# A change to a kernel

A Trainium2 kernel in raw Bass. Each change is traced through the code before it is run; then its result is given, and at the end why.

## The inputs

From the reference program:

~~~python
D_MODEL = 1024
BATCH = 1
SEQ = 512
DEPTH = 1
GLA_HEADS = 4
GLA_DK = 128
GLA_DV = 128
GLA_RANK = 16
GLA_TAU = 16.0
GLA_CHUNK = 64
CONV_CH = D_MODEL // 2
CONV_K = 3
SWA_Q_HEADS = 8
SWA_KV_HEADS = 2
SWA_HEAD_DIM = 64
SWA_WINDOW = 128
D_FF = 2816
FFN_CONV_K = 3
N_BRANCH = 3
EPS = 1e-6
MIX_SIZES = (
    GLA_HEADS * GLA_DK,
    GLA_HEADS * GLA_DK,
    GLA_HEADS * GLA_DV,
    GLA_HEADS * GLA_DV,
    GLA_RANK,
    CONV_CH,
    CONV_CH,
    CONV_CH,
    SWA_Q_HEADS * SWA_HEAD_DIM,
    SWA_KV_HEADS * SWA_HEAD_DIM,
    SWA_KV_HEADS * SWA_HEAD_DIM,
    N_BRANCH * D_MODEL,
)
D_IN_TOTAL = sum(MIX_SIZES)
N_META = 16
D_MIX = 2 * D_MODEL
HG_WIDTH = D_MIX // 2
HG_DK = 128
HG_HEADS = HG_WIDTH // 128
HG_DV = HG_WIDTH // HG_HEADS
HG_KEY = HG_HEADS * HG_DK
HG_CHUNK = 16
M2_WIDTH = D_MIX - HG_WIDTH
M2_HEADDIM = 64
M2_HEADS = M2_WIDTH // M2_HEADDIM
M2_STATE = 128
M2_GROUPS = 2
M2_HPG = M2_HEADS // M2_GROUPS
M2_GN = M2_GROUPS * M2_STATE
M2_CONV = 4
def setup_inputs(seed=0):
    out = dict(first_inputs(seed))
    for name, value in second_inputs(seed + 1).items():
        if name != "x":
            out[name + "_2"] = value
    return out
def setup_inputs(seed=0):
    import zlib
    import numpy as np
    out = dict(_drawn_inputs(seed))
    spreads = {}
    factors = {'gla_b_alpha': 8.0,
     'gla_norm_g': 7.108,
     'swa_sinks': 8.0,
     'g_ffn': 3.373,
     'hg_lb_logits_2': 8.0,
     'hg_norm_w_2': 3.248,
     'm2_conv_b_2': 3.42,
     'm2_d_2': 2.761,
     'ffn_conv_b_2': 4.798}
    for name, (base, spread) in spreads.items():
        noise = np.random.default_rng([zlib.crc32(name.encode()), seed]).standard_normal(out[name].shape)
        drawn = base * np.exp(spread * noise) if base else spread * noise
        out[name] = jnp.asarray(drawn.astype(out[name].dtype))
    for name, factor in factors.items():
        out[name] = (out[name] * factor).astype(out[name].dtype)
    return out
~~~

## The kernel

This version passes the check below. Parts that the changes do not touch are left out, as marked.

~~~python
from contextlib import ExitStack
import numpy as np
import concourse.bass as bass
from concourse import mybir
ALU = mybir.AluOpType
ACT = mybir.ActivationFunctionType
AXX = mybir.AxisListType.X
F32 = mybir.dt.float32
F32R = mybir.dt.float32r
I32 = mybir.dt.int32
P = 128
D = 1024
KD = D // P
SEQ = 512
META = 16
T2 = META + SEQ
BLK = 128
NBLK = SEQ // BLK
BANK = 512
EPS = 1e-6
GLA_H, GLA_C, GLA_RANK, GLA_TAU = 4, 64, 16, 16.0
SWA_G, SWA_T, SWA_HD, SWA_W = 2, 4, 64, 128
CONV_T = 4
FF = 2816
FT = FF // P
HG_H, HG_C, HG_S = 8, 32, 16
M2_T, M2_H, M2_G, M2_P = 8, 16, 2, 64
SUB = BLK // HG_C
USED = META - 4
UNIT = 128
PER = 8
RAW = 3
SPL = 3
AHEAD = SPL - 1
def plan():
    groups = []
    def full(kind, n, matrix, col, op="u", k=KD, k0=0):
        groups.append((kind, n, [(matrix, k0 + i, col, op, i) for i in range(k)]))
# ... lines 39 to 91 left out
NG = len(GROUPS)
FIRST_UNIT = [0]
for _g in GROUPS:
    FIRST_UNIT.append(FIRST_UNIT[-1] + len(_g[2]))
UNITS = [u for g in GROUPS for u in g[2]]
SLABS = -(-len(UNITS) // PER)
GROUP_OF = {(k, i): n for n, (k, i, _) in enumerate(GROUPS)}
ENDS = sorted({FIRST_UNIT[g + 1] - 1 for g in range(NG)}
              | {min(PER * (s + 1), len(UNITS)) - 1 for s in range(SLABS)})
END_NO = {u: n + 1 for n, u in enumerate(ENDS)}
def group_end(g):
    return END_NO[FIRST_UNIT[g + 1] - 1]
def slab_end(s):
    return END_NO[min(PER * (s + 1), len(UNITS)) - 1]
SLOTS1, SLOTS2 = 3, 2
def slot_of(g):
    return g % SLOTS1 if g < FIRST2 else SLOTS1 + (g - FIRST2) % SLOTS2
TURN = []
# ... lines 110 to 114 left out
def columns(g):
    kind = GROUPS[g][0]
    if g < FIRST2 or kind == "down2":
        return META, T2
    return (USED, T2) if kind in ("oh", "om", "up2") else (0, T2)
def base_of(g):
    n = columns(g)[1] - columns(g)[0]
    if g < FIRST2:
        return slot_of(g) * BANK
    first = 2 * BANK * (slot_of(g) - SLOTS1)
    return first if n <= BANK else first + BANK - n // 2
def halves(n):
    return [(0, n)] if n <= BANK else [(0, n // 2), (n // 2, n)]
SSM_SUM = 6 * BANK - T2 // 2
PCOL, NPAR = {}, 0
# ... lines 130 to 136 left out
    after = {g: [] for g in range(NG)}
    def put(kind, idx, *what):
        after[GROUP_OF[(kind, idx)]].extend(what)
# ... lines 140 to 155 left out
        after[g].sort(key=lambda s: s[0] == "prep")
# ... lines 157 to 187 left out
STEPS = schedule()
NORMS = ["g_mix", "g_ffn", "norm1", "norm2", "final"]
TILE_NO = {}
# ... lines 191 to 203 left out
BOTH = ("gr", "hg", "hf", "hq", "up", "up2", "mx", "mb", "mc", "mz")
PART_NO = {g: n + 1 for n, g in enumerate(g for g in range(NG) if GROUPS[g][0] in BOTH)}
def m2_channel(kind, i):
    return i + {"mx": 0, "mb": M2_T, "mc": M2_T + M2_G}[kind]
def norm_columns(which):
    return {"norm2": (USED, T2)}.get(which, (META, T2))
def program(nc, weights, xT, metaT, params, consts, cmask, w_alpha, outT):
    with ExitStack() as ctx:
        def sb(name, shape, dt=F32, scope=ctx):
            return scope.enter_context(nc.sbuf_tensor(name, shape, dt))
        def sem(name):
            return ctx.enter_context(nc.semaphore(name))
        ps = ctx.enter_context(nc.psum_tensor("ps", [P, 8, BANK], F32))
# ... lines 217 to 235 left out
        def pc(name, i=0, rows=P):
            return par[0:rows, PCOL[name] + i:PCOL[name] + i + 1]
        def carve(arena):
            at = [0]
            def take(*shape, at_=None):
                n = int(np.prod(shape))
                a = at[0] if at_ is None else at_
                at[0] = max(at[0], a + n)
                v = arena[:, a:a + n]
                if len(shape) == 2:
                    v = v.rearrange("p (a b) -> p a b", b=shape[1])
                if len(shape) == 3:
                    v = v.rearrange("p (a b c) -> p a b c", b=shape[1], c=shape[2])
                return v
# ... lines 250 to 271 left out
        take, at = carve(arena1[:, :])
# ... lines 273 to 295 left out
        take, at = carve(arena2[:, :])
# ... lines 297 to 300 left out
        KC = take(NBLK, (SUB + 1) * BLK)
# ... lines 302 to 315 left out
        cv = take(2, T2, at_=8 * T2)
        m_cols = take(2, NBLK, M2_H, at_=10 * T2)
        m_colm = take(2, M2_H, at_=10 * T2 + 2 * NBLK * M2_H)
        m_a = take(1, at_=10 * T2 + 2 * NBLK * M2_H + 2 * M2_H)
        m_al = take(2, NBLK, at_=10 * T2 + 2 * NBLK * M2_H + 2 * M2_H + 8)
        m_dte = take(2, NBLK, at_=10 * T2 + 2 * NBLK * M2_H + 2 * M2_H + 24)
        m_dec = take(2, NBLK, at_=10 * T2 + 2 * NBLK * M2_H + 2 * M2_H + 32)
        m_dtm = take(2, at_=10 * T2 + 2 * NBLK * M2_H + 2 * M2_H + 40)
        o2 = 12 * T2
        m_y = take(M2_T, T2, at_=o2)
        o2 += M2_T * T2
        m_bt = take(2, NBLK, P, at_=o2)
        m_btm = take(2, P, at_=o2 + 8 * P)
        m_cb = take(2, NBLK, BLK, at_=o2 + 10 * P)
        m_cbm = take(2, META, at_=o2 + 18 * P)
        o2 += 18 * P + 2 * META
        m_x = take(2, T2, at_=o2)
        o2 += 2 * T2
        m_er = take(2, T2, at_=o2)
        o2 += 2 * T2
        m_at = take(2, NBLK, BLK, at_=o2)
        m_atm = take(2, META, at_=o2 + 8 * BLK)
        o2 += 8 * BLK + 2 * META
        m_xt = take(3, NBLK, P, at_=o2)
        m_xtm = take(3, P, at_=o2 + 12 * P)
        o2 += 15 * P
        m_st = take(NBLK, P, at_=11 * T2)
        assert max(o2, hg_end) <= N3, (o2, hg_end, N3)
        par_in, meta_in, alpha_in = sem("par_in"), sem("meta_in"), sem("alpha_in")
        x_in = [sem(f"x_in{i}") for i in range(KD // 2)]
        w_in = [sem(f"w_in{i}") for i in range(RAW)]
        w_hi_ok, w_lo_ok, unit_end = sem("w_hi_ok"), sem("w_lo_ok"), sem("unit_end")
        acc_free = [sem(f"acc_free{i}") for i in range(SLOTS1 + SLOTS2)]
        dve_chain, act_chain, zeroed = sem("dve_chain"), sem("act_chain"), sem("zeroed")
        sq_ok, sq_added, sum_ok, rstd_ok = sem("sq_ok"), sem("sq_added"), sem("sum_ok"), sem("rstd_ok")
        sq2_ok, sq2_added, meta_sq, meta_sum = sem("sq2_ok"), sem("sq2_added"), sem("meta_sq"), sem("meta_sum")
        first_rstd, scaled_sum = sem("first_rstd"), sem("scaled_sum")
        u_full, u_hi_ok, u_lo_ok = sem("u_full"), sem("u_hi_ok"), sem("u_lo_ok")
        out_ok, out_done = sem("out_ok"), sem("out_done")
        tile_lo = sem("tile_lo")
        act_part, silu_ok, f_ok = sem("act_part"), sem("silu_ok"), sem("f_ok")
        negb_ok, lbd_ok, lbe_ok, lb_ok = sem("negb_ok"), sem("lbd_ok"), sem("lbe_ok"), sem("lb_ok")
        pa_ok, sp_ok, cum_ok, exp_ok, ready = (sem(x) for x in ("pa_ok", "sp_ok", "cum_ok", "exp_ok", "ready"))
        st_a, st_b, st_c, st_d = sem("st_a"), sem("st_b"), sem("st_c"), sem("st_d")
        attn_ok, tok_ok, state_ok, o_ok, r_ok = (sem(x) for x in ("attn_ok", "tok_ok", "state_ok", "o_ok", "r_ok"))
        sw_s, sw_m, sw_e, sw_p, sw_t, sw_pt, sw_o = (sem(f"swa_{x}") for x in
                                                     ("scores", "max", "exp", "prob", "turned", "probT", "out"))
        sv_t, sv_ok, sw_hi, sw_lo = sem("sv_turned"), sem("sv_ok"), sem("swa_hi"), sem("swa_lo")
        ssm_sem = {x: sem("ssm_" + x) for x in
                   ("a0", "dt", "cum", "turned", "cols", "bct", "bt", "cb", "x", "A", "row", "diff", "exp", "alast",
                    "dte", "xt", "attn", "ce", "B", "state", "C", "y", "sq", "sum", "r", "n")}
        block = ctx.enter_context(nc.Block())
        def acc(g, rows=P):
            c0, c1 = columns(g)
            return pf[0:rows, base_of(g):base_of(g) + c1 - c0]
        def product_done(eng, g):
            eng.wait_ge(unit_end, group_end(g))
        def evacuated(eng, g):
            eng.wait_ge(acc_free[slot_of(g)], TURN[g] + 1)
        def sums(which):
            c0, c1 = norm_columns(which)
            first = 7 * BANK if c1 - c0 <= BANK else 7 * BANK - (c1 - c0) // 2
            return first, c1 - c0
        def residual_ready(eng, which, k):
            if which == "g_mix":
                eng.wait_ge(x_in[k // 2], 16)
            else:
                evacuated(eng, GROUP_OF[({"g_ffn": "wo", "norm1": "down", "norm2": "om", "final": "down2"}[which], k)])
        def main(v):
            return v[:, META:T2].rearrange("p (b t) -> p b t", t=BLK)
        @block.sync
        def _(sp):
# ... lines 388 to 391 left out
            for s in range(SLABS):
                if s >= RAW:
                    sp.wait_ge(w_lo_ok, s - RAW + 1)
                n = min(PER, len(UNITS) - PER * s) * UNIT
                sp.dma_start(w_raw[:, s % RAW, 0:n], weights[s, :, 0:n]).then_inc(w_in[s % RAW], 16)
                if s == 0:
# ... lines 398 to 407 left out
        def _(pool):
            for s in range(SLABS):
                n = min(PER, len(UNITS) - PER * s) * UNIT
                pool.wait_ge(w_hi_ok, s + 1)
                nc.gpsimd.tensor_tensor(w_lo[:, s % SPL, 0:n], w_raw[:, s % RAW, 0:n], w_hi[:, s % SPL, 0:n],
                                        ALU.subtract).then_inc(w_lo_ok, 1)
        @block.tensor
        def _(pe):
            def mm(out, lhsT, rhs, start=True, stop=True):
                return nc.tensor.matmul(out, lhsT, rhs, start=start, stop=stop)
            def turn(out, x):
                k = x.shape[0]
                return nc.tensor.transpose(out, x, ident[0:k, 0:k])
# ... lines 421 to 463 left out
            def norm(which):
                first, n = sums(which)
                pe.wait_ge(zeroed, 1)
                pe.wait_ge(sq_added, (KD - 1) * (NORMS.index(which) + 1))
                for a, b in halves(n):
                    last = mm(pf[:, first + a:first + b], ones[:, :], r_bc[:, a:b])
                if which == "norm1":
                    pe.wait_ge(meta_sum, 1)
                    mm(ps[:, 5, 0:META], ones[:, :], ffn[:, 4, 0:META])
                    pe.wait_ge(sq2_added, KD - 1)
                    last = mm(ps[:, 6, :], ones[:, :], ffn[:, 0, :])
                last.then_inc(sum_ok, 1)
            def prep(n):
                if n < GLA_H:
                    if n == 0:
                        evacuated(pe, GROUP_OF[("ga", 0)])
                        pe.wait_ge(alpha_in, 16)
                    else:
                        pe.wait_ge(sp_ok, n)
                    mm(ps[:, 7, :], wal[0:GLA_RANK, n * P:(n + 1) * P], ga_sb[0:GLA_RANK, :]).then_inc(pa_ok, 1)
# ... lines 484 to 514 left out
            def head_b(n):
                gla = n < GLA_H
                kt, vt = (g_ktok, g_vtok) if gla else (h_ktok, h_vtok)
                pe.wait_ge(tok_ok, n + 1)
                pe.wait_ge(attn_ok, n + 1)
                if not gla:
                    mm(ps[:, 7, 272:400], h_ktm[0:META, :], h_vtm[0:META, :])
                for b in range(NBLK - 1):
                    last = mm(ps[:, 4, b * BLK:(b + 1) * BLK], kt[:, b, :], vt[:, b, :])
                last.then_inc(st_b, 1)
# ... lines 525 to 537 left out
            def head_d(n):
                gla = n < GLA_H
                pe.wait_ge(o_ok, n + 1)
                last = mm(ps[:, 6, :], ones[:, :], g_osq if gla else h_osq[:, META:T2])
                if not gla:
                    last = mm(ps[:, 7, 416:432], ones[:, :], h_osq[:, 0:META])
                last.then_inc(st_d, 1)
            def swa_v():
                evacuated(pe, GROUP_OF[("sv", 0)])
                for b in range(NBLK):
                    last = turn(ps[:, 4, b * P:(b + 1) * P], s_vf[:, b * P:(b + 1) * P])
                last.then_inc(sv_t, 1)
# ... lines 550 to 564 left out
            def swa_b(n):
                b = n // SWA_G
                pe.wait_ge(sw_p, n + 1)
                if n:
                    pe.wait_ge(sw_pt, n)
                for t in range(SWA_T):
                    for j in range(1 if b == 0 else 0, 2):
                        col = 6 * BANK + 256 * t + BLK * j
                        last = turn(pf[:, col:col + BLK], s_P[:, t, j * BLK:(j + 1) * BLK])
                last.then_inc(sw_t, 1)
            def swa_c(n):
                b, g = n // SWA_G, n % SWA_G
                lo = slice(SWA_HD * g, SWA_HD * (g + 1))
                pe.wait_ge(sw_pt, n + 1)
                if n:
                    pe.wait_ge(sw_lo, n)
                for t in range(SWA_T):
                    js = range(1 if b == 0 else 0, 2)
                    for j in js:
                        last = mm(ps[lo, 3, t * BLK:(t + 1) * BLK], s_vtok[:, b - 1 + j, lo], s_PT[:, t, j, :],
                                  start=(j == js[0]), stop=(j == 1))
                last.then_inc(sw_o, 1)
            S = ssm_sem
            def ssm_dt():
                pe.wait_ge(S["cum"], 1)
                pe.wait_ge(r_ok, GLA_H + HG_H)
                for i, v in enumerate((ac_t, dt_t)):
                    for b in range(NBLK):
                        turn(ps[:, 7, 64 * i + 16 * b:64 * i + 16 * b + 16],
                             v[0:M2_H, META + b * BLK:META + (b + 1) * BLK])
                    last = turn(ps[0:META, 7, 128 + 16 * i:144 + 16 * i], v[0:M2_H, 0:META])
                last.then_inc(S["turned"], 1)
            def ssm_bc(g):
                pe.wait_ge(S["x"], 2 * M2_G if g else 2 * M2_G)
                pe.wait_ge(S["cols"], 1)
                if g:
                    pe.wait_ge(S["bt"], g)
                    pe.wait_ge(S["cb"], g)
                for b in range(NBLK):
                    cols = slice(META + b * BLK, META + (b + 1) * BLK)
                    turn(ps[:, 4, b * P:(b + 1) * P], m_bc[:, g, cols])
                    mm(ps[:, 5, b * P:(b + 1) * P], m_bc[:, g, cols], m_bc[:, 2 + g, cols])
                turn(ps[0:META, 7, 0:128], m_bc[:, g, 0:META])
                mm(ps[0:META, 7, 128:144], m_bc[:, g, 0:META], m_bc[:, 2 + g, 0:META]).then_inc(S["bct"], 1)
            def ssm_a(t):
# ... lines 610 to 613 left out
                else:
                    pe.wait_ge(S["y"], t)
                    pe.wait_ge(S["state"], t)
                for i in range(2):
                    pick = ident[0:M2_H, 2 * t + i:2 * t + i + 1].broadcast_to((M2_H, P))
# ... lines 619 to 623 left out
            def ssm_b(t):
                g = t // 4
                pe.wait_ge(S["xt"], t + 1)
                mm(ps[:, 7, 160:288], m_btm[0:META, g, :], m_xtm[0:META, 2, :])
                for b in range(NBLK - 1):
                    last = mm(ps[:, 6, b * P:(b + 1) * P], m_bt[:, g, b, :], m_xt[:, 2, b, :])
                last.then_inc(S["B"], 1)
            def ssm_c(t):
                pe.wait_ge(S["state"], t + 1)
                pe.wait_ge(S["attn"], t + 1)
                for i in range(2):
                    rows = slice(M2_P * i, M2_P * (i + 1))
                    for b in range(NBLK):
                        out = ps[rows, 4, b * P:(b + 1) * P]
                        mm(out, m_xt[:, 1, b, rows], m_at[:, i, b, :], stop=False)
                        mm(out, m_st[:, b, rows], m_er[:, i, META + b * BLK:META + (b + 1) * BLK], start=False)
                    last = mm(ps[rows, 7, 288:304], m_xtm[0:META, 1, rows], m_atm[0:META, i, :])
                last.then_inc(S["C"], 1)
            def ssm_sum(t):
                pe.wait_ge(S["sq"], t + 1)
                if t == 0:
                    pe.wait_ge(S["state"], M2_T)
                if t == 4:
                    pe.wait_ge(S["r"], 1)
                for a, b in halves(T2):
                    last = mm(pf[:, SSM_SUM + a:SSM_SUM + b], ones[:, :], cv[:, t % 2, a:b],
                              start=(t % 4 == 0), stop=(t % 4 == 3))
                last.then_inc(S["sum"], 1)
            stages = {"norm": norm, "group": group, "prep": prep, "head_a": head_a, "head_b": head_b,
                      "head_c": head_c, "head_d": head_d, "swa_v": lambda _: swa_v(), "swa_a": swa_a,
# ... lines 654 to 659 left out
        def _(act):
            chain = [0]
            table = [None]
            def f(out, in_, func, **k):
                if func in (ACT.Tanh, ACT.Sigmoid, ACT.Silu):
                    table[0] = func
                return nc.scalar.activation(out, in_, func, **k)
            def exp_ln():
                if table[0] != "exp_ln":
                    nc.scalar.preload_act_table_set("natural_log_exp_and_others")
                    table[0] = "exp_ln"
            def link(ins):
                chain[0] += 1
                ins.then_inc(act_chain, 1)
                act.wait_ge(act_chain, chain[0])
            split = [0]
            def split_weights(g):
                until = min(SLABS, (FIRST_UNIT[g + 1] - 1) // PER + AHEAD + 1)
                for s in range(split[0], until):
                    n = min(PER, len(UNITS) - PER * s) * UNIT
                    act.wait_ge(w_in[s % RAW], 16 * (s // RAW + 1))
                    if s >= SPL:
                        act.wait_ge(unit_end, slab_end(s - SPL))
                    f(w_hi[:, s % SPL, 0:n], w_raw[:, s % RAW, 0:n], ACT.Copy).then_inc(w_hi_ok, 1)
                split[0] = max(split[0], until)
            conv_no = [0]
            def group(g):
# ... lines 687 to 693 left out
                if kind == "ga":
                    f(ga_sb[0:GLA_RANK, :], x[0:GLA_RANK, :], ACT.Copy).then_inc(free, 1)
                elif kind == "gq":
                    if i:
                        act.wait_ge(ready, i)
                    f(qf1, x, ACT.Copy, scale=float(P) ** -0.5).then_inc(free, 1)
                elif kind == "gk":
                    f(kf1, x, ACT.Copy).then_inc(free, 1)
                elif kind in ("gv", "hi"):
                    n = i if kind == "gv" else GLA_H + i
                    if i:
                        act.wait_ge(st_a, n)
                    f(vf1 if kind == "gv" else vf2, x, ACT.Copy).then_inc(free, 1)
                elif kind in ("gr", "hg"):
                    gate = (g_gate if kind == "gr" else h_gate)[:, i % 2, :]
                    if i >= 2:
                        act.wait_ge(tile_lo, TILE_NO[("y" if kind == "gr" else "v", i - 2)])
                    f(gate, x, ACT.Tanh, scale=0.5).then_inc(act_part, 1)
                elif kind in ("hf", "hq"):
                    act.wait_ge(ready, GLA_H + max(i - 1, 0))
                    if i == 0:
                        act.wait_ge(lb_ok, 1)
                    f((f2 if kind == "hf" else q2)[i % 2], x, ACT.Tanh, scale=0.5).then_inc(act_part, 1)
                elif kind == "sk":
                    act.wait_ge(ready, GLA_H)
                    f(s_k, x, ACT.Copy).then_inc(free, 1)
                elif kind == "sv":
                    f(s_vf, x, ACT.Copy).then_inc(free, 1)
                elif kind == "sq":
                    f(s_q[:, i, :], x, ACT.Copy, scale=float(SWA_HD) ** -0.5).then_inc(free, 1)
                elif kind == "cc":
                    if i == 0:
                        act.wait_ge(tile_lo, TILE_NO[("y", GLA_H - 1)])
                    else:
                        evacuated(act, GROUP_OF[("cx", i - 1)])
                    f(c_c, x, ACT.Copy).then_inc(free, 1)
                elif kind == "gate":
                    m, br = i
# ... lines 732 to 737 left out
                elif kind in ("up", "up2"):
# ... lines 739 to 744 left out
                    if kind == "up":
                        f(dst, x, ACT.Identity, scale=pc("fconv", 3 * c + 2)).then_inc(act_part, 1)
                    else:
                        f(dst, x[:, META - USED:], ACT.Identity, scale=pc("fconv2", 3 * c + 2),
                          bias=pc("fconvb2", c)).then_inc(act_part, 1)
                    if half:
                        evacuated(act, g - 1)
                        f(ffn[:, 4 + j % 2, :], ffn[:, (j % 2) * 2, :], ACT.Silu).then_inc(silu_ok, 1)
                elif kind == "dt":
# ... lines 754 to 758 left out
                    link(f(sp1[0:M2_H, :], y, ACT.Abs, bias=b))
                    f(dt_t[0:M2_H, :], y, ACT.Relu, bias=b).then_inc(free, 1)
                    link(f(sp1[0:M2_H, :], sp1[0:M2_H, :], ACT.Exp, scale=-1.0))
                    f(sp1[0:M2_H, :], sp1[0:M2_H, :], ACT.Ln, bias=ones[0:M2_H, 0:1]).then_inc(ssm_sem["dt"], 1)
                elif kind in ("mb", "mc", "mx"):
                    c = m2_channel(kind, i)
# ... lines 765 to 770 left out
                    evacuated(act, g)
                    f(cv[:, 1, :], cv[:, 0, :], ACT.Tanh, scale=0.5).then_inc(silu_ok, 1)
                elif kind == "mz":
                    if i >= 2:
                        act.wait_ge(ssm_sem["sum"], i - 1)
                    else:
                        act.wait_ge(ssm_sem["x"], 2 * M2_G + M2_T)
                    f(cv[:, i % 2, :], x, ACT.Tanh, scale=0.5).then_inc(act_part, 1)
            def root(out, x, n):
                link(f(out, x, ACT.Ln, scale=1.0 / n, bias=pc("eps")))
                return f(out, out, ACT.Exp, scale=-0.5)
# ... lines 782 to 799 left out
            def norm(which):
# ... lines 801 to 809 left out
                if which == "norm1":
# ... lines 811 to 814 left out
                    link(f(r_bc[:, META:T2], t, ACT.Ln, scale=1.0 / D, bias=pc("eps")))
                    f(r_bc[:, :], r_bc[:, :], ACT.Exp, scale=-0.5).then_inc(rstd_ok, 1)
                    c0, n = 0, T2
                else:
                    root(r_bc[:, 0:n], pf[:, first:first + n], D).then_inc(rstd_ok, 1)
                if which != "final":
                    for k in range(KD):
                        act.wait_ge(u_full, KD * i + k + 1)
                        f(u_hi[:, k, c0:c1], full[:, k % 2, 0:n], ACT.Copy).then_inc(u_hi_ok, 1)
            def bounds(_):
                act.wait_ge(lbd_ok, 1)
                f(lb, lb, ACT.Exp).then_inc(lbe_ok, 1)
            def prep(n):
                exp_ln()
                if n < GLA_H:
# ... lines 830 to 835 left out
                    f(gt1, gt1, ACT.Ln, bias=ones[:, 0:1])
                    f(gt2, x, ACT.Relu, scale=-1.0, bias=negb[:, n:n + 1]).then_inc(sp_ok, 1)
                    act.wait_ge(cum_ok, n + 1)
                    s = 1.0 / GLA_TAU
                    f(ge[:, 0, :], ge[:, 0, :], ACT.Exp, scale=-s)
                    f(ge[:, 1, :], ge[:, 1, :], ACT.Exp, scale=s)
                    f(ge[:, 2, :], ge[:, 2, :], ACT.Exp, scale=s)
                    f(ge[:, 3, :], gcum, ACT.Exp, scale=-s).then_inc(exp_ok, 1)
                else:
                    act.wait_ge(f_ok, n - GLA_H + 1)
# ... lines 846 to 848 left out
                    f(e2[:, 1, :], bc2, ACT.Exp, scale=-1.0)
                    f(h_mid, h_mid, ACT.Exp).then_inc(exp_ok, 1)
            def head_a(n):
                act.wait_ge(st_a, n + 1)
                gla = n < GLA_H
                f(g_ktok if gla else h_ktok, ps[:, 5, :].rearrange("p (b t) -> p b t", t=BLK), ACT.Copy)
                last = f(g_vtok if gla else h_vtok, ps[:, 6, :].rearrange("p (b t) -> p b t", t=BLK), ACT.Copy)
                if not gla:
                    act.wait_ge(attn_ok, n + 1)
                    f(h_ktm[0:META, :], ps[0:META, 7, 16:144], ACT.Copy)
                    last = f(h_vtm[0:META, :], ps[0:META, 7, 144:272], ACT.Copy)
                last.then_inc(tok_ok, 1)
# ... lines 861 to 874 left out
            def head_d(n):
                exp_ln()
                act.wait_ge(st_d, n + 1)
                if n < GLA_H:
                    last = root(g_or, ps[:, 6, :], P)
                else:
                    f(h_or[:, META:T2], ps[:, 6, :], ACT.Ln, scale=1.0 / P, bias=pc("eps"))
                    link(f(h_or[:, 0:META], ps[:, 7, 416:432], ACT.Ln, scale=1.0 / P, bias=pc("eps")))
                    last = f(h_or, h_or, ACT.Exp, scale=-0.5)
                last.then_inc(r_ok, 1)
            def swa_v(_):
                act.wait_ge(sv_t, 1)
                f(s_vtok, ps[:, 4, :].rearrange("p (b t) -> p b t", t=P), ACT.Copy).then_inc(sv_ok, 1)
            def swa_a(n):
                c0 = SWA_W if n < SWA_G else 0
                act.wait_ge(sw_m, n + 1)
                if n:
                    act.wait_ge(sw_t, n)
                else:
                    act.wait_ge(st_c, GLA_H)
                for t in range(SWA_T):
                    f(s_P[:, t, c0:], s_L[:, t, c0:], ACT.Exp, bias=s_small[:, 1, t:t + 1],
                      accum_out=s_small[:, 3, t:t + 1])
                f(s_small[:, 4, :], s_small[:, 2, :], ACT.Exp).then_inc(sw_e, 1)
            def swa_b(n):
                act.wait_ge(sw_t, n + 1)
                j = 1 if n < SWA_G else 0
                if n:
                    act.wait_ge(sw_o, n)
                f(s_PT[:, :, j:, :], pf[:, 6 * BANK:8 * BANK].rearrange("p (t j c) -> p t j c", j=2, c=BLK)[:, :, j:, :],
                  ACT.Copy).then_inc(sw_pt, 1)
            S = ssm_sem
            def ssm_dt(_):
                act.wait_ge(S["turned"], 1)
                f(m_cols, ps[:, 7, 0:128].rearrange("p (a b h) -> p a b h", a=2, b=NBLK), ACT.Copy)
                f(m_colm[0:META], ps[0:META, 7, 128:160].rearrange("p (a h) -> p a h", a=2), ACT.Copy)\
                    .then_inc(S["cols"], 1)
            def ssm_bc(g):
                act.wait_ge(S["bct"], g + 1)
                if g == 0:
                    act.wait_ge(tile_lo, TILE_NO[("v", HG_H - 1)])
                f(m_bt[:, g], ps[:, 4, :].rearrange("p (b t) -> p b t", t=P), ACT.Copy)
                act.wait_ge(S["cb"], g + 1)
                f(m_btm[0:META, g, :], ps[0:META, 7, 0:128], ACT.Copy).then_inc(S["bt"], 1)
            def ssm_a(t):
                act.wait_ge(S["A"], t + 1)
                for i in range(2):
                    f(m_er[:, i, META:T2], ps[:, 4 + i, :], ACT.Exp)
                    ends = ps[:, 4 + i, :].rearrange("p (b t) -> p b t", t=BLK)[:, :, BLK - 1]
                    f(m_al[:, i, :], ends, ACT.Copy)
                    last = f(m_dec[:, i, :], ends, ACT.Exp)
                last.then_inc(S["row"], 1)
                act.wait_ge(S["diff"], t + 1)
                f(m_at, m_at, ACT.Exp)
                f(m_atm[0:META], m_atm[0:META], ACT.Exp)
                f(m_dte, m_dte, ACT.Exp)
                f(m_dtm[0:META, :], m_dtm[0:META, :], ACT.Exp).then_inc(S["exp"], 1)
            def ssm_norm(g):
                exp_ln()
                act.wait_ge(S["sum"], 4 * g + 4)
                act.wait_ge(S["C"], M2_T)
                root(m_er[:, g, :], pf[:, SSM_SUM:SSM_SUM + T2], SEQ).then_inc(S["r"], 1)
            stages = {"square": square, "norm": norm, "bounds": bounds, "group": group, "prep": prep, "head_a": head_a, "head_c": head_c,
                      "head_d": head_d, "swa_v": swa_v, "swa_a": swa_a, "swa_b": swa_b, "ssm_dt": ssm_dt,
                      "ssm_bc": ssm_bc, "ssm_a": ssm_a, "ssm_norm": ssm_norm}
            for kind, i in STEPS:
                if kind in stages:
                    nc.scalar.drain()
                    stages[kind](i)
        @block.vector
        def _(dve):
            chain = [0]
            V = nc.vector
            S = ssm_sem
            def link(ins):
                chain[0] += 1
                ins.then_inc(dve_chain, 1)
                dve.wait_ge(dve_chain, chain[0])
            def tt(out, a, b, op):
                return V.tensor_tensor(out, a, b, op)
            def mul(out, a, b):
                return V.tensor_tensor(out, a, b, ALU.mult)
            def half_mul(out, a, b):
                return V.scalar_tensor_tensor(out=out, in0=a, scalar=0.5, in1=b, op0=ALU.mult, op1=ALU.mult)
            def madd(out, a, s, b):
                return V.scalar_tensor_tensor(out=out, in0=a, scalar=s, in1=b, op0=ALU.mult, op1=ALU.add)
            def twice_silu(out, th, x):
                return V.scalar_tensor_tensor(out=out, in0=th, scalar=1.0, in1=x, op0=ALU.add, op1=ALU.mult)
            def parts(hi, lo, x):
                link(V.tensor_copy(hi, x))
                tt(lo, x, hi, ALU.subtract).then_inc(tile_lo, 1)
            def group(g):
                kind, i, _ = GROUPS[g]
                free = acc_free[slot_of(g)]
                x = acc(g)
                if kind in BOTH:
                    dve.wait_ge(act_part, PART_NO[g])
                elif kind in ("y", "wo", "down", "oh", "om", "down2", "cx", "cb"):
                    product_done(dve, g)
                if kind in ("gr", "hg"):
                    gate = (g_gate if kind == "gr" else h_gate)[:, i % 2, :]
                    twice_silu(gate, gate, x).then_inc(free, 1)
                elif kind == "hf":
                    V.tensor_scalar(f2[i % 2], f2[i % 2], lb1[:, i:i + 1], lb[:, i:i + 1], ALU.mult, ALU.add).then_inc(free, 1)
                    dve.wait_ge(free, TURN[g] + 1)
                    V.tensor_scalar(k2, f2[i % 2], -1.0, 1.0, ALU.mult, ALU.add).then_inc(f_ok, 1)
                elif kind == "hq":
                    twice_silu(q2[i % 2], q2[i % 2], x).then_inc(free, 1)
                elif kind == "cx":
# ... lines 984 to 987 left out
                    dve.wait_ge(free, TURN[g] + 1)
                    link(V.tensor_scalar(c_y, c_u[:, 2:], pc("conv", 3 * i + 2), None, ALU.mult))
                    link(madd(c_y, c_u[:, 1:SEQ + 1], pc("conv", 3 * i + 1), c_y))
                    link(madd(c_y, c_u[:, 0:SEQ], pc("conv", 3 * i), c_y))
# ... lines 992 to 1033 left out
                elif kind in ("mb", "mc", "mx"):
# ... lines 1035 to 1041 left out
                    link(twice_silu(out, cv[:, 1, :], dst))
                    V.tensor_scalar(out, out, 0.5, None, ALU.mult).then_inc(S["x"], 1)
                elif kind == "mz":
                    z = cv[:, i % 2, :]
                    twice_silu(z, z, x).then_inc(free, 1)
                    dve.wait_ge(free, TURN[g] + 1)
                    link(half_mul(m_y[:, i, :], m_y[:, i, :], z))
                    mul(z, m_y[:, i, :], m_y[:, i, :]).then_inc(S["sq"], 1)
            def square(which_k):
                which, k = which_k
# ... lines 1052 to 1084 left out
                def scaled(out, k, g, cols, r):
                    return V.scalar_tensor_tensor(out=out, in0=h_res[:, k, cols], scalar=g, in1=r,
                                                  op0=ALU.mult, op1=ALU.mult)
                def gain(k):
                    if two:
                        scaled(full[:, k % 2, 0:META], k, pc("norm1", k), slice(0, META), r_bc[:, 0:META])
                        return scaled(full[:, k % 2, META:T2], k, gain1[:, k:k + 1], slice(META, T2), r_bc[:, META:T2])
                    return scaled(full[:, k % 2, 0:n], k, pc(which, k), slice(c0, c1), r_bc[:, 0:n])
                def low(k):
                    dve.wait_ge(u_hi_ok, KD * i + k + 1)
                    tt(u_lo[:, k, c0:c1], full[:, k % 2, 0:n], u_hi[:, k, c0:c1], ALU.subtract)\
                        .then_inc(u_lo_ok, 1)
# ... lines 1097 to 1111 left out
            def bounds(_):
                a, b = PCOL["lb0"], PCOL["lb1"]
                tt(lb, par[:, b:b + HG_H], par[:, a:a + HG_H], ALU.subtract).then_inc(lbd_ok, 1)
                dve.wait_ge(lbe_ok, 1)
                link(V.tensor_scalar(lb, lb, 1.0, None, ALU.add))
                link(V.reciprocal(lb, lb))
                link(V.tensor_scalar(lb1, lb, -0.5, 0.5, ALU.mult, ALU.add))
                tt(lb, lb, lb1, ALU.add).then_inc(lb_ok, 1)
            def second_start(part):
                if part == 0:
                    for k in range(KD):
                        V.scalar_tensor_tensor(out=h_res[:, k, META:T2], in0=h_res[:, k, META:T2],
                                               scalar=pc("g_final", k), in1=e2[:, 0, META:T2],
                                               op0=ALU.mult, op1=ALU.mult)
                else:
                    V.memset(KC, 0.0)
                    V.memset(h_attn, 0.0)
                    V.memset(h_am, 0.0)
                    V.memset(h_step, 0.0)
                    V.memset(h_head, 0.0)
            def bc(v, n):
                return v.unsqueeze(len(v.shape)).broadcast_to(tuple(v.shape) + (n,))
            def prep(n):
                if n < GLA_H:
# ... lines 1136 to 1141 left out
                    tt(e[1], cum, bc(cum[:, :, GLA_C // 2 - 1], GLA_C), ALU.subtract)
                    tt(e[2], cum, bc(cum[:, :, GLA_C - 1], GLA_C), ALU.subtract).then_inc(cum_ok, 1)
                    dve.wait_ge(exp_ok, n + 1)
                    evacuated(dve, GROUP_OF[("gq", n)])
# ... lines 1146 to 1165 left out
                link(V.tensor_copy(h_mid, whole[:, :, HG_S - 1]))
                tt(whole[:, :, 0:HG_S], whole[:, :, 0:HG_S], bc(h_mid, HG_S), ALU.subtract).then_inc(cum_ok, 1)
                dve.wait_ge(exp_ok, n + 1)
                dve.wait_ge(st_c, n)
                kc = KC.rearrange("p b (c t) -> p b c t", t=BLK + HG_C)
                def sub(v):
                    return v[:, META:T2].rearrange("p (b c t) -> p b c t", c=SUB, t=HG_C)
                def four(v):
                    return v.rearrange("p (b c) -> p b c", c=SUB)
# ... lines 1175 to 1195 left out
            def head_a(n):
                gla = n < GLA_H
                dve.wait_ge(st_a, n + 1)
                m4 = msk[:, :].unsqueeze(1).broadcast_to((P, NBLK, BLK))
                last = V.copy_predicated(g_attn if gla else h_attn, m4,
                                         ps[:, 4, :].rearrange("p (b t) -> p b t", t=BLK))
                if not gla:
                    last = V.copy_predicated(h_am[0:META, :], msk[0:META, 0:META], ps[0:META, 7, 0:16])
                last.then_inc(attn_ok, 1)
# ... lines 1205 to 1218 left out
            def head_d(n):
                gla = n < GLA_H
                dve.wait_ge(r_ok, n + 1)
                i = n if gla else n - GLA_H
                o, r, gate = (g_o, g_or, g_gate) if gla else (h_o, h_or, h_gate)
                hi, lo = (y_hi, y_lo) if gla else (v_hi, v_lo)
                link(V.scalar_tensor_tensor(out=o, in0=o, scalar=pc("gla_norm" if gla else "hg_norm", i), in1=r,
                                            op0=ALU.mult, op1=ALU.mult))
                link(half_mul(o, o, gate[:, i % 2, :]))
                parts(hi[:, i, :], lo[:, i, :], o)
            def swa_a(n):
# ... lines 1230 to 1239 left out
                V.tensor_scalar(s_small[:, 1, :], s_small[:, 0, :], -1.0, None, ALU.mult)
                tt(s_small[:, 2, :], sink, s_small[:, 0, :], ALU.subtract).then_inc(sw_m, 1)
                dve.wait_ge(sw_e, n + 1)
                link(tt(s_small[:, 5, :], s_small[:, 3, :], s_small[:, 4, :], ALU.add))
                link(V.reciprocal(s_small[:, 5, :], s_small[:, 5, :]))
                mul(s_P[:, :, c0:], s_P[:, :, c0:], bc(s_small[:, 5, :], 256 - c0)).then_inc(sw_p, 1)
            def swa_c(n):
                b, g = n // SWA_G, n % SWA_G
                rows = slice(SWA_HD * g, SWA_HD * (g + 1))
                dve.wait_ge(sw_o, n + 1)
                x = ps[rows, 3, :].rearrange("p (t c) -> p t c", c=BLK)
                hi = y_hi[rows, 8:12, b * BLK:(b + 1) * BLK]
                link(V.tensor_copy(hi, x))
                tt(y_lo[rows, 8:12, b * BLK:(b + 1) * BLK], x, hi, ALU.subtract).then_inc(sw_lo, 1)
            def ssm_dt(_):
                V.memset(m_cb, 0.0)
                link(V.memset(m_cbm, 0.0))
            def ssm_bc(g):
                dve.wait_ge(S["bct"], g + 1)
                m4 = msk[:, :].unsqueeze(1).broadcast_to((P, NBLK, BLK))
                V.copy_predicated(m_cb[:, g], m4, ps[:, 5, :].rearrange("p (b t) -> p b t", t=BLK))
                V.copy_predicated(m_cbm[0:META, g, :], msk[0:META, 0:META], ps[0:META, 7, 128:144])\
                    .then_inc(S["cb"], 1)
            def ssm_a(t):
                g, h0 = t // 4, 2 * t
                rm = slice(0, META)
                dve.wait_ge(S["A"], t + 1)
                dve.wait_ge(S["cols"], 1)
                dve.wait_ge(S["row"], t + 1)
                for i in range(2):
                    for b in range(NBLK):
                        V.tensor_scalar(m_at[:, i, b, :], ps[:, 4 + i, b * BLK:(b + 1) * BLK],
                                        m_cols[:, 0, b, h0 + i:h0 + i + 1], 0.0, ALU.subtract, ALU.min)
                    V.tensor_scalar(m_atm[rm, i, :], ps[rm, 7, 16 * i:16 * i + 16], m_colm[rm, 0, h0 + i:h0 + i + 1],
                                    0.0, ALU.subtract, ALU.min)
                    tt(m_dtm[rm, i:i + 1], ps[rm, 7, 16 * i + 15:16 * i + 16], m_colm[rm, 0, h0 + i:h0 + i + 1],
                       ALU.subtract)
                tt(m_dte, m_al, m_cols[:, 0, :, h0:h0 + 2].rearrange("p b i -> p i b"), ALU.subtract)\
                    .then_inc(S["diff"], 1)
                for i in range(2):
                    mul(m_er[:, i, META:T2], m_er[:, i, META:T2], m_bc[:, 2 + g, META:T2])
                xt = ps[:, 6, :].rearrange("p (b i d) -> p b i d", b=NBLK, i=2)
                xtm = ps[rm, 7, 32:160].rearrange("p (i d) -> p i d", i=2)
                split = "p b (i d) -> p b i d"
                mul(m_xt[:, 1].rearrange(split, i=2), xt, bc(m_cols[:, 1, :, h0:h0 + 2], M2_P))
                mul(m_xtm[rm, 1, :].rearrange("p (i d) -> p i d", i=2), xtm, bc(m_colm[rm, 1, h0:h0 + 2], M2_P))
                dve.wait_ge(S["exp"], t + 1)
                mul(m_dte, m_dte, m_cols[:, 1, :, h0:h0 + 2].rearrange("p b i -> p i b"))
                link(mul(m_dtm[rm, :], m_dtm[rm, :], m_colm[rm, 1, h0:h0 + 2]))
                mul(m_xt[:, 2].rearrange(split, i=2), xt, bc(m_dte.rearrange("p i b -> p b i"), M2_P))
                mul(m_xtm[rm, 2, :].rearrange("p (i d) -> p i d", i=2), xtm, bc(m_dtm[rm, :], M2_P))\
                    .then_inc(S["xt"], 1)
                for i in range(2):
                    mul(m_at[:, i], m_at[:, i], m_cb[:, g])
                    last = mul(m_atm[rm, i, :], m_atm[rm, i, :], m_cbm[rm, g, :])
                last.then_inc(S["attn"], 1)
            def ssm_b(t):
                dve.wait_ge(S["B"], t + 1)
                link(V.tensor_copy(m_st[:, 0, :], ps[:, 7, 160:288]))
                for b in range(NBLK - 1):
                    for i in range(2):
                        c = slice(M2_P * i, M2_P * (i + 1))
                        last = madd(m_st[:, b + 1, c], m_st[:, b, c], m_dec[:, i, b:b + 1],
                                    ps[:, 6, b * P + M2_P * i:b * P + M2_P * (i + 1)])
                    if b < NBLK - 2:
                        link(last)
                last.then_inc(S["state"], 1)
            def ssm_c(t):
                dve.wait_ge(S["C"], t + 1)
                madd(m_y[:, t, META:T2], m_x[:, t % 2, META:T2], pc("m2d", t), ps[:, 4, :])
                madd(m_y[:, t, 0:META], m_x[:, t % 2, 0:META], pc("m2d", t), ps[:, 7, 288:304]).then_inc(S["y"], 1)
            def ssm_norm(g):
                dve.wait_ge(S["r"], g + 1)
                product_done(dve, GROUP_OF[("oh", KD - 1)])
                for t in range(4 * g, 4 * g + 4):
                    y = m_y[:, t, :]
                    link(V.scalar_tensor_tensor(out=y, in0=y, scalar=pc("m2norm", t), in1=m_er[:, g, :],
                                                op0=ALU.mult, op1=ALU.mult))
                    parts(v_hi[:, t, :], v_lo[:, t, :], y)
            stages = {"square": square, "norm": norm, "bounds": bounds, "second_start": second_start, "group": group, "prep": prep, "head_a": head_a, "head_b": head_b,
# ... lines 1320 to 1339 left out
    def rows_of(name, k):
        if name == "w_swa_o":
            return np.r_[k * SWA_HD:(k + 1) * SWA_HD, (k + SWA_T) * SWA_HD:(k + SWA_T + 1) * SWA_HD]
        return slice(k * P, (k + 1) * P)
    def cols_of(col):
        if isinstance(col, tuple):
            return np.r_[col[0]:col[0] + SWA_HD, col[1]:col[1] + SWA_HD]
        return slice(col, col + P)
# ... lines 1348 to 1354 left out
    def put(name, v):
        p[:, PCOL[name]:PCOL[name] + v.shape[1]] = v
    def tiles(v):
        return v.reshape(-1, P).T
    def taps(v):
        return v.reshape(v.shape[0], -1, P).transpose(2, 1, 0).reshape(P, -1)
# ... lines 1361 to 1379 left out
def kernel(**inputs):
    import concourse.bacc as bacc
    from concourse.bass_utils import run_bass_kernel_spmd
    arrays = lay_out({k: np.asarray(v) for k, v in inputs.items()})
    nc = bacc.Bacc("TRN2", target_bir_lowering=False, num_devices=1)
    args = [nc.dram_tensor(k, v.shape, mybir.dt.from_np(v.dtype), kind="ExternalInput").ap()
            for k, v in arrays.items()]
    out = nc.dram_tensor("outT", (D, SEQ), F32, kind="ExternalOutput").ap()
    program(nc, *args, out)
    r = run_bass_kernel_spmd(nc, [arrays], core_ids=[0])
    return np.ascontiguousarray(r.results[0]["outT"].T)[None]
~~~

## The check

Each version is built for the chip and then run in the instruction-level simulator with its race detector on. The run must end, and the outputs must be finite and agree with the reference within bounds. A version can fail by a data race, a semaphore race, a deadlock, NaN or inf, wrong values, a read of memory that it has not written, or a refusal by the build. The simulator fills memory that was never written with NaN and refuses most reads of bytes that still belong to an earlier tile.

## Change 1, to the kernel above

~~~diff
--- before.py
+++ after.py
@@ -339,6 +339,9 @@
         m_xt = take(3, NBLK, P, at_=o2)
         m_xtm = take(3, P, at_=o2 + 12 * P)
         o2 += 15 * P
+        m_neg = take(NBLK, M2_H, at_=o2)
+        m_negm = take(M2_H, at_=o2 + NBLK * M2_H)
+        o2 += (NBLK + 1) * M2_H
         m_st = take(NBLK, P, at_=11 * T2)
         assert max(o2, hg_end) <= N3, (o2, hg_end, N3)
         par_in, meta_in, alpha_in = sem("par_in"), sem("meta_in"), sem("alpha_in")
@@ -363,7 +366,7 @@
         sv_t, sv_ok, sw_hi, sw_lo = sem("sv_turned"), sem("sv_ok"), sem("swa_hi"), sem("swa_lo")
         ssm_sem = {x: sem("ssm_" + x) for x in
                    ("a0", "dt", "cum", "turned", "cols", "bct", "bt", "cb", "x", "A", "row", "diff", "exp", "alast",
-                    "dte", "xt", "attn", "ce", "B", "state", "C", "y", "sq", "sum", "r", "n")}
+                    "decay", "dte", "xt", "attn", "ce", "B", "state", "C", "y", "sq", "sum", "r", "n")}
         block = ctx.enter_context(nc.Block())
         def acc(g, rows=P):
             c0, c1 = columns(g)
@@ -907,6 +910,8 @@
             def ssm_dt(_):
                 act.wait_ge(S["turned"], 1)
                 f(m_cols, ps[:, 7, 0:128].rearrange("p (a b h) -> p a b h", a=2, b=NBLK), ACT.Copy)
+                f(m_neg, ps[:, 7, 0:64].rearrange("p (b h) -> p b h", b=NBLK), ACT.Copy, scale=-1.0)
+                f(m_negm[0:META], ps[0:META, 7, 128:144], ACT.Copy, scale=-1.0)
                 f(m_colm[0:META], ps[0:META, 7, 128:160].rearrange("p (a h) -> p a h", a=2), ACT.Copy)\
                     .then_inc(S["cols"], 1)
             def ssm_bc(g):
@@ -922,13 +927,18 @@
                     f(m_er[:, i, META:T2], ps[:, 4 + i, :], ACT.Exp)
                     ends = ps[:, 4 + i, :].rearrange("p (b t) -> p b t", t=BLK)[:, :, BLK - 1]
                     f(m_al[:, i, :], ends, ACT.Copy)
-                    last = f(m_dec[:, i, :], ends, ACT.Exp)
+                    f(m_dec[:, i, :], ends, ACT.Exp)
+                    last = f(m_atm[0:META, i, :], ps[0:META, 7, 16 * i:16 * i + 16], ACT.Exp,
+                             bias=m_negm[0:META, 2 * t + i:2 * t + i + 1])
                 last.then_inc(S["row"], 1)
                 act.wait_ge(S["diff"], t + 1)
-                f(m_at, m_at, ACT.Exp)
-                f(m_atm[0:META], m_atm[0:META], ACT.Exp)
                 f(m_dte, m_dte, ACT.Exp)
                 f(m_dtm[0:META, :], m_dtm[0:META, :], ACT.Exp).then_inc(S["exp"], 1)
+                for i in range(2):
+                    h = 2 * t + i
+                    for b in range(NBLK):
+                        last = f(m_at[:, i, b, :], ps[:, 4 + i, b * BLK:(b + 1) * BLK], ACT.Exp, bias=m_neg[:, b, h:h + 1])
+                last.then_inc(S["decay"], 1)
             def ssm_norm(g):
                 exp_ln()
                 act.wait_ge(S["sum"], 4 * g + 4)
@@ -960,6 +970,8 @@
                 return V.scalar_tensor_tensor(out=out, in0=a, scalar=s, in1=b, op0=ALU.mult, op1=ALU.add)
             def twice_silu(out, th, x):
                 return V.scalar_tensor_tensor(out=out, in0=th, scalar=1.0, in1=x, op0=ALU.add, op1=ALU.mult)
+            def bounded(out, a, b):
+                return V.scalar_tensor_tensor(out=out, in0=a, scalar=1.0, in1=b, op0=ALU.min, op1=ALU.mult)
             def parts(hi, lo, x):
                 link(V.tensor_copy(hi, x))
                 tt(lo, x, hi, ALU.subtract).then_inc(tile_lo, 1)
@@ -1267,11 +1279,6 @@
                 dve.wait_ge(S["cols"], 1)
                 dve.wait_ge(S["row"], t + 1)
                 for i in range(2):
-                    for b in range(NBLK):
-                        V.tensor_scalar(m_at[:, i, b, :], ps[:, 4 + i, b * BLK:(b + 1) * BLK],
-                                        m_cols[:, 0, b, h0 + i:h0 + i + 1], 0.0, ALU.subtract, ALU.min)
-                    V.tensor_scalar(m_atm[rm, i, :], ps[rm, 7, 16 * i:16 * i + 16], m_colm[rm, 0, h0 + i:h0 + i + 1],
-                                    0.0, ALU.subtract, ALU.min)
                     tt(m_dtm[rm, i:i + 1], ps[rm, 7, 16 * i + 15:16 * i + 16], m_colm[rm, 0, h0 + i:h0 + i + 1],
                        ALU.subtract)
                 tt(m_dte, m_al, m_cols[:, 0, :, h0:h0 + 2].rearrange("p b i -> p i b"), ALU.subtract)\
@@ -1289,9 +1296,10 @@
                 mul(m_xt[:, 2].rearrange(split, i=2), xt, bc(m_dte.rearrange("p i b -> p b i"), M2_P))
                 mul(m_xtm[rm, 2, :].rearrange("p (i d) -> p i d", i=2), xtm, bc(m_dtm[rm, :], M2_P))\
                     .then_inc(S["xt"], 1)
+                dve.wait_ge(S["decay"], t + 1)
                 for i in range(2):
-                    mul(m_at[:, i], m_at[:, i], m_cb[:, g])
-                    last = mul(m_atm[rm, i, :], m_atm[rm, i, :], m_cbm[rm, g, :])
+                    bounded(m_at[:, i], m_at[:, i], m_cb[:, g])
+                    last = bounded(m_atm[rm, i, :], m_atm[rm, i, :], m_cbm[rm, g, :])
                 last.then_inc(S["attn"], 1)
             def ssm_b(t):
                 dve.wait_ge(S["B"], t + 1)
~~~

### Trace

**Step 1. The hunks in order.**
1. Arena 2: `m_neg` [P,4,16] and `m_negm` [P,16] are taken after `m_xtm`, and `o2` grows by 80 words.
2. `ssm_sem` gains `decay`.
3. ACT `ssm_dt`: two scaled copies from bank 7 into `m_neg` and `m_negm`.
4. ACT `ssm_a`: `m_atm` is now Exp from bank 7 with a bias, before `row`. The in-place Exps of `m_at` and `m_atm` go. After `exp`, eight Exps read banks 4 and 5 into `m_at`, and the last increments `decay`.
5. DVE gains `bounded`, which is min 1 and then multiply.
6. DVE `ssm_a` loses the subtract/min writes of `m_at` and `m_atm`.
7. DVE waits on `decay` and uses `bounded` in place of `mul`.

**Step 2. Space and place of `m_neg`.** T2 = 528. The offsets run 12·528 = 6336, then +4224 = 10560, +2336 = 12896, +1056 = 13952, +1056 = 15008, +1056 = 16064, +1920 = 17984 words. `m_neg` is words 17984 to 18047, `m_negm` is 18048 to 18063, and the new `o2` is 18064. `m_st` sits at 11·528 = 5808 to 6319, so it does not meet them, and no printed `m_` buffer reaches 17984. The bound is `assert max(o2, hg_end) <= N3`. N3 and `hg_end` are in lines left out, so the total cannot be formed. The growth is 320 bytes per partition.

**Step 3. Could `m_neg` land on live HG data?** ACT `ssm_dt` waits only for `S["turned"]`. PE raises it after `pe.wait_ge(r_ok, GLA_H + HG_H)`, so ACT's `head_d` has run for every head. DVE's last `head_d` may still be reading `h_o`, `h_or` and the gate. Whether any of those reaches word 17984 depends on the HG takes left out. This stays an unseen line; the printed code shows no overlap.

**Step 4. Shapes and legality of the new copies.** `ps[:, 7, 0:64]` viewed as (4,16) matches `m_neg`. PE writes `ac_t` turns at `64*0+16*b`, so columns 0 to 63 hold the cumulative values, and `ps[0:META, 7, 128:144]` holds the meta ones (i = 0). Both are written before `turned`. A fp32 ACT read from PSUM into SBUF is legal. All of these copies precede the one that increments `cols`, so bank 7 stays held until then: PE `ssm_bc` waits on `S["cols"]` before it writes bank 7 again. The copies sit in front of the incrementing instruction on the same strict FIFO engine.

**Step 5. Bias read after write.** `m_neg` is written in `ssm_dt` and read in `ssm_a`, both on ACT. The Trainium skill's VectorE page warns that same-engine reads can be stale, a ScalarE `scale` operand included. Here `nc.scalar.drain()` precedes every stage, so the copies are finished. The bias is `m_neg[:, b, h:h+1]`, [P,1], and `m_negm[0:META, h:h+1]`, [16,1], which matches its output's partitions. With t = 7, i = 1, h = 15, which is in range.

**Step 6. `m_atm` moved to ACT and earlier.** At trip t = 3, is the t = 2 reader finished? PE `ssm_c(2)` reads `m_atm` and increments C. DVE `ssm_c(2)` waits on C and raises y to 3. PE `ssm_a(3)` has `pe.wait_ge(S["y"], t)`, so y ≥ 3 precedes A = 4, which ACT awaits. The same chain covers `m_at` and DVE's in-place products. Trip 7 is the same with y ≥ 7. For t = 0 the branch in lines 610 to 613 is left out, but ACT itself has passed `tile_lo` for `("v", HG_H - 1)` in `ssm_bc(0)`, which follows DVE's HG work.

**Step 7. Bank 7 and bank 4/5 sharing.** ACT reads bank 7 columns 0 to 31 before `row`. DVE's bank 7 reads follow `dve.wait_ge(S["row"], t + 1)`, and PE `ssm_b` writes bank 7 only after `xt`, which follows `row`. After `exp`, ACT reads banks 4 and 5. DVE in that span reads only `xt` (bank 6) and `xtm` (bank 7). PE `ssm_b` writes 6 and 7. There is no collision.

**Step 8. Who next writes banks 4 and 5?** PE `ssm_c(t)` writes bank 4 after `attn` ≥ t+1, and DVE increments `attn` after `dve.wait_ge(S["decay"], t + 1)`. PE `ssm_a(t+1)` writes bank 5 after y ≥ t+1, later still. `SSM_SUM` is 6·512−264 = 2808, which spans bank 5 and bank 6. `ssm_sum(0)` waits for `S["state"]` of 8, and DVE gives that in `ssm_b(7)`, after its own decay wait of 8. Second-phase accumulators lie in banks 0 to 3: slot 0 at most 1024 words from word 248, slot 1 from word 1272 to 1800. That closes PSUM.

**Step 9. Waits removed and new.** `exp` used to certify `m_at`; that duty is now on `decay`, raised once per t by ACT alone and awaited at t+1. `m_atm` is certified by `row`, which DVE has already awaited. ACT needs only A and `diff` to reach `decay`, and `diff` comes before DVE's new wait, so no cycle arises. `diff` is raised by the `m_dte` subtraction; the `m_dtm` subtractions stand before it as before, and the writes that were dropped were not its only cover. The printed semaphores number about a hundred, below the 256 on the core, of which some are reserved.

**Step 10. Arithmetic.** On the kept triangle the value is exp(row − col) with row − col ≤ 0. A rounding excess gives slightly more than 1, which min 1 turns into 1, just as min 0 before Exp did. Off the kept triangle row − col is positive. The old clamp kept Exp at 1; now Exp sees up to the whole block's decay. Past about 88 the fp32 result is +inf.

Does it spread? `bounded` computes min(inf, 1)·cb = 1·cb, and `m_cb` is 0 there by memset plus `copy_predicated` under the mask. The product is 0. No inf·0 occurs, and −inf is not reachable. The `m_atm` case is identical with `m_cbm`. PE reads `m_at` only after `attn`, so the inf never leaves that buffer.

Is the overflow reached? The decay and dt parameters are not printed. Whether a transient inf in SBUF is itself refused is not shown; the stated demand is that outputs be finite.

**Step 11. `bounded` operands.** in0 and out are the same [P,4,128] view element for element, in1 is `m_cb[:, g]` of the same shape, and all are SBUF starting at partition 0. No quadrants differ. The scalars are immediates.

**Step 12. Weighing.** Nothing printed fails for certain. Three doubts remain: a transient inf in `m_at`, the unseen N3, and the HG bytes under `m_neg`. The riskiest new access is ACT's late read of banks 4 and 5, closed by `dve.wait_ge(S["decay"], t + 1)` ahead of `attn`. The forecast is that the version passes, with an inf on the way as the most likely alternative.

Verdict before the run: it passes the check (chance of passing: 66 in 100).

### Result

The version produced NaN or inf.

~~~text
NonfiniteError: dt.float32@ps_set+2048:[[4096, 128], [1, 128]]_acted has 1837 nonfinite elements, 11.212158203125%
~~~

## Trying a fix

Step 10 names it: `ps_set+2048` with 128 columns is bank 4, block 0, and 1837 `_acted` values of that Exp overflowed. The argument must be bounded before Exp; Relu of col − row on ACT does so without DVE. The `m_atm` Exp needs the same.

~~~diff
--- before.py
+++ after.py
@@ -340,7 +340,4 @@
         m_xtm = take(3, P, at_=o2 + 12 * P)
         o2 += 15 * P
-        m_neg = take(NBLK, M2_H, at_=o2)
-        m_negm = take(M2_H, at_=o2 + NBLK * M2_H)
-        o2 += (NBLK + 1) * M2_H
         m_st = take(NBLK, P, at_=11 * T2)
         assert max(o2, hg_end) <= N3, (o2, hg_end, N3)
@@ -911,6 +908,4 @@
                 act.wait_ge(S["turned"], 1)
                 f(m_cols, ps[:, 7, 0:128].rearrange("p (a b h) -> p a b h", a=2, b=NBLK), ACT.Copy)
-                f(m_neg, ps[:, 7, 0:64].rearrange("p (b h) -> p b h", b=NBLK), ACT.Copy, scale=-1.0)
-                f(m_negm[0:META], ps[0:META, 7, 128:144], ACT.Copy, scale=-1.0)
                 f(m_colm[0:META], ps[0:META, 7, 128:160].rearrange("p (a h) -> p a h", a=2), ACT.Copy)\
                     .then_inc(S["cols"], 1)
@@ -929,6 +924,6 @@
                     f(m_al[:, i, :], ends, ACT.Copy)
                     f(m_dec[:, i, :], ends, ACT.Exp)
-                    last = f(m_atm[0:META, i, :], ps[0:META, 7, 16 * i:16 * i + 16], ACT.Exp,
-                             bias=m_negm[0:META, 2 * t + i:2 * t + i + 1])
+                    last = f(m_atm[0:META, i, :], ps[0:META, 7, 16 * i:16 * i + 16], ACT.Relu, scale=-1.0,
+                             bias=m_colm[0:META, 0, 2 * t + i:2 * t + i + 1])
                 last.then_inc(S["row"], 1)
                 act.wait_ge(S["diff"], t + 1)
@@ -938,6 +933,9 @@
                     h = 2 * t + i
                     for b in range(NBLK):
-                        last = f(m_at[:, i, b, :], ps[:, 4 + i, b * BLK:(b + 1) * BLK], ACT.Exp, bias=m_neg[:, b, h:h + 1])
-                last.then_inc(S["decay"], 1)
+                        last = f(m_at[:, i, b, :], ps[:, 4 + i, b * BLK:(b + 1) * BLK], ACT.Relu, scale=-1.0,
+                                 bias=m_cols[:, 0, b, h:h + 1])
+                link(last)
+                f(m_atm[0:META], m_atm[0:META], ACT.Exp, scale=-1.0)
+                f(m_at, m_at, ACT.Exp, scale=-1.0).then_inc(S["decay"], 1)
             def ssm_norm(g):
                 exp_ln()
~~~

Exp now sees only −max(col − row, 0), so both decay buffers stay within one and the masked triangle is finite. `link(last)` orders the Relu writes before the in-place Exps, and DVE reads neither buffer before `decay`. The negated copies lose their use and go, which removes the arena doubt. The remaining risk is a hidden race at the first trip's early `m_atm` write, whose earlier users are partly left out. Chance of passing: 88 in 100.

The patched version passed the check.

The pass confirms that an in-range exponent clears the inf; no run tests the `m_atm` hunk or the removed arena takes alone, and the patched version was not run on a chip. That "the `m_atm` Exp needs the same" is not shown: the reported Exp is the first of its trip's eight, and both `m_atm` Exps of that trip stand before it on ACT and raised no report. The patch cures the fault. It gives up the fused Exp straight from PSUM and the negated copies, but keeps the subtraction on ACT. The min in `bounded` is now redundant, so `mul` would do.

## Why change 1 failed

The deciding rule comes from the message: the activation's own result is tested for finiteness, not only the outputs. Before the change, `0.0, ALU.subtract, ALU.min` stood ahead of the Exp and kept every result written to `m_at` and `m_atm` at or below about 1.

On a chip the printed arithmetic likely does no harm: min(inf, 1) is 1, and `m_cb` is 0 where masked. This was not run.

The trace in hindsight. Step 10 reached the fault, then dropped it because "the inf never leaves that buffer" and "the stated demand is that outputs be finite". That reading was too narrow: the check also lists "NaN or inf" among the failures, without limiting it to outputs. Step 12 left "a transient inf in `m_at`" as a mere doubt and forecast a pass.

The printed code pointed the other way. The deleted min was the only bound on the Exp's input, and the new line applied Exp to the raw difference over a whole 128-column block. The exact decay values are not printed, so certainty was not available, but an overflow past 88.7 over at most 127 steps needs only about 0.7 a step.

Step 8's start words 248 and 1272 hold only for groups of 528 columns. By `base_of`, `down2` with 512 columns starts at words 0 and 1024, and the groups of 516 columns start at 254 and 1278. All of them stay in banks 0 to 3, so its conclusion stands.

To carry over. When a clamp is moved from before an Exp to after it, bound the Exp's input over the masked elements as well, unless its range is known to stay below about 88.7. A later min and a zero mask protect the final product, not the Exp's own result, which this checker tests.
